# A change to a kernel

A Trainium2 kernel in raw Bass for eight cores. Each change is traced through the code before it is run; then its result is given, and at the end why.

## The inputs

From the reference program:

~~~python
D_MODEL = 1024
BATCH = 8
SEQ = 2048
DEPTH = 2
GRID_W = 64
ROPE_THETA = 10000.0
EPS = 1e-6
Q_BLOCK = 128
A_HEADS = 8
A_KV_HEADS = 2
A_HEAD_DIM = 64
B_HEADS = 8
B_NOPE_DIM = 64
B_ROPE_DIM = 32
B_V_DIM = 64
B_Q_RANK = 256
B_KV_RANK = 256
C_HEADS = 4
C_DK = 128
C_DV = 128
C_GATE_RANK = 16
C_TAU = 16.0
C_CHUNK = 64
N_BRANCH = 3
D_FF = 2816
N_EXPERTS = 8
TOP_K = 2
D_FF_EXPERT = 3584
N_DENSE = (DEPTH + 1) // 2
N_MOE = DEPTH // 2
IN_SIZES = (A_HEADS * A_HEAD_DIM, A_KV_HEADS * A_HEAD_DIM, A_KV_HEADS * A_HEAD_DIM,
            B_Q_RANK, B_KV_RANK, B_ROPE_DIM,
            C_HEADS * C_DK, C_HEADS * C_DK, C_HEADS * C_DV, C_HEADS * C_DV, C_GATE_RANK, C_GATE_RANK,
            N_BRANCH * D_MODEL)
IN_WIDTH = sum(IN_SIZES)
kernel_name = 'hybrid_gated_gqa_mla_gla_moe_encoder'
def setup_inputs(seed: int = 0) -> dict:
    key = jax.random.key(seed)
    keys = jax.random.split(key, 28)
    def nrm(i, shape, scale):
        return scale * jax.random.normal(keys[i], shape, dtype=jnp.float32)
    def gain(i, shape):
        return 1.0 + nrm(i, shape, 0.01)
    return {
        'x': nrm(0, (BATCH, SEQ, D_MODEL), 1.0),
        'w_in': nrm(1, (DEPTH, D_MODEL, IN_WIDTH), D_MODEL ** -0.5),
        'b_gate': nrm(2, (DEPTH, N_BRANCH * D_MODEL), 0.02),
        'g_mix': gain(3, (DEPTH, D_MODEL)),
        'g_a_q': gain(4, (DEPTH, A_HEAD_DIM)),
        'g_a_k': gain(5, (DEPTH, A_HEAD_DIM)),
        'g_b_q': gain(6, (DEPTH, B_Q_RANK)),
        'w_b_q_up': nrm(7, (DEPTH, B_Q_RANK, B_HEADS * (B_NOPE_DIM + B_ROPE_DIM)), B_Q_RANK ** -0.5),
        'g_b_kv': gain(8, (DEPTH, B_KV_RANK)),
        'w_b_kv_up': nrm(9, (DEPTH, B_KV_RANK, B_HEADS * (B_NOPE_DIM + B_V_DIM)), B_KV_RANK ** -0.5),
        'w_c_af_up': nrm(10, (DEPTH, C_GATE_RANK, C_HEADS * C_DK), C_GATE_RANK ** -0.5),
        'b_c_af': nrm(11, (DEPTH, C_HEADS * C_DK), 0.1),
        'w_c_ab_up': nrm(12, (DEPTH, C_GATE_RANK, C_HEADS * C_DK), C_GATE_RANK ** -0.5),
        'b_c_ab': nrm(13, (DEPTH, C_HEADS * C_DK), 0.1),
        'g_c_out': gain(14, (DEPTH, C_DV)),
        'w_pa': nrm(15, (DEPTH, A_HEADS * A_HEAD_DIM, D_MODEL), (A_HEADS * A_HEAD_DIM) ** -0.5),
        'w_pb': nrm(16, (DEPTH, B_HEADS * B_V_DIM, D_MODEL), (B_HEADS * B_V_DIM) ** -0.5),
        'w_pc': nrm(17, (DEPTH, C_HEADS * C_DV, D_MODEL), (C_HEADS * C_DV) ** -0.5),
        'w_out': nrm(18, (DEPTH, D_MODEL, D_MODEL), D_MODEL ** -0.5),
        'g_ffn': gain(19, (DEPTH, D_MODEL)),
        'w_ff_gate': nrm(20, (N_DENSE, D_MODEL, D_FF), D_MODEL ** -0.5),
        'w_ff_up': nrm(21, (N_DENSE, D_MODEL, D_FF), D_MODEL ** -0.5),
        'w_ff_down': nrm(22, (N_DENSE, D_FF, D_MODEL), D_FF ** -0.5),
        'w_router': nrm(23, (N_MOE, D_MODEL, N_EXPERTS), D_MODEL ** -0.5),
        'w_e_gate': nrm(24, (N_MOE, N_EXPERTS, D_MODEL, D_FF_EXPERT), D_MODEL ** -0.5),
        'w_e_up': nrm(25, (N_MOE, N_EXPERTS, D_MODEL, D_FF_EXPERT), D_MODEL ** -0.5),
        'w_e_down': nrm(26, (N_MOE, N_EXPERTS, D_FF_EXPERT, D_MODEL), D_FF_EXPERT ** -0.5),
        'g_final': gain(27, (D_MODEL,)),
    }
~~~

## The kernel

This version passes the check below. Parts that the changes do not touch are left out, as marked.

~~~python
import numpy as np
import concourse.bass as bass
import concourse.mybir as mybir
from concourse.bass_utils import run_bass_kernel_spmd
from contextlib import ExitStack
F32 = mybir.dt.float32
BF16 = mybir.dt.bfloat16
AF = mybir.ActivationFunctionType
ALU = mybir.AluOpType
AX = mybir.AxisListType
T = 2048
D = 1024
NT = 16
# ... lines 14 to 16 left out
NEXP = 8
DFFE = 3584
EPS = 1e-6
ENGS = ("sp", "act", "dve", "pool", "pe")
SEM_EPOCH = 30000
CAP = 608
CAPT = (CAP + 127) // 128
SLOTS = 2048
I32 = mybir.dt.int32
class Gauge:
# ... lines 27 to 31 left out
    def see(self, *aps):
        for a in aps:
            if isinstance(a, bass.AP):
                self.names.add(a.tensor.name)
        return self
    def ew(self, out, *aps, extra=0.0):
        a, b = {"act": (0.19, 0.00081), "dve": (0.16, 0.00104), "pool": (0.2, 0.0021)}.get(self.eng, (0.1, 0.001))
        n = max([x.free_size() for x in (out,) + aps if isinstance(x, bass.AP)])
        self.t += a + b * n + extra
# ... lines 41 to 51 left out
    def copy(self, out=None, in_=None):
        return self.ew(out, in_)
    def tensor_copy(self, out=None, in_=None):
        return self.ew(out, in_)
    def tensor_tensor(self, out=None, in0=None, in1=None, op=None):
        return self.ew(out, in0, in1)
    def scalar_tensor_tensor(self, out=None, in0=None, scalar=None, in1=None, op0=None, op1=None):
        return self.ew(out, in0, in1, scalar)
    def tensor_scalar(self, out=None, in0=None, scalar1=None, scalar2=None, op0=None, op1=None):
        return self.ew(out, in0, scalar1, scalar2)
    def tensor_reduce(self, out=None, in_=None, axis=None, op=None):
        return self.ew(out, in_)
    def memset(self, out, value):
        return self.ew(out)
    def reciprocal(self, out=None, in_=None):
        return self.ew(out, in_, extra=0.0054 * out.free_size())
    def dma_start(self, out=None, in_=None):
# ... lines 69 to 75 stand in the diff
    def nop(self):
        self.t += 0.05
        return self
HOP = 0.1
DMA_LAT = 2.2
DMA_KB_US = 330.0
AHEAD = 0.25
class Sched:
    def __init__(self, nc, es):
        self.nc = nc
        self.es = es
        self.ops = []
        self.last_writer = {}
# ... lines 89 to 92 left out
        self.tiles = {}
        self.top = (nc.sbuf_base + 63) // 64 * 64
        self.uid = 0
    def alloc(self, stack, name, shape, dt):
        off = self.top
        t, self.top = self.alloc_at(name, shape, dt, off)
        def free():
            self.top = off
        stack.callback(free)
        return t
    def arena(self, off):
        at = [off]
        def tile(name, shape, dt):
            t, at[0] = self.alloc_at(name, shape, dt, at[0])
            return t
        tile.at = at
        return tile
    def alloc_at(self, name, shape, dt, off):
# ... lines 111 to 115 left out
        before = set()
        for o in self.tiles.values():
            if o["lo"] < off + size and off < o["hi"]:
                before |= o["ops"]
                before |= o["before"]
        inner = set()
        for i in before:
            inner |= self.ops[i]["deps"]
        self.tiles[t.name] = dict(lo=off, hi=off + size, ops=set(), before=frozenset(before - inner))
        for n in [n for n, o in self.tiles.items() if n != t.name and off <= o["lo"] and o["hi"] <= off + size]:
            del self.tiles[n]
        return t, off + size
    def op(self, eng, fn, reads=(), writes=(), dma=None, dma_batch=False, extra=()):
        deps = set(extra)
        for k in reads:
            w = self.last_writer.get(k)
            if w is not None:
                deps.add(w)
            if isinstance(k, tuple) and k and k[0] == "ps":
                for r in self.readers.get(k, ()):
                    if self.ops[r]["eng"] != eng:
                        deps.add(r)
        for k in writes:
            w = self.last_writer.get(k)
            if w is not None:
                deps.add(w)
            for r in self.readers.get(k, ()):
                deps.add(r)
        idx = len(self.ops)
        g = Gauge(eng)
        if fn is not None:
            fn(g)
        for n in g.names:
            o = self.tiles.get(n)
            if o is not None:
                deps |= o["before"]
                o["ops"].add(idx)
        o = dict(eng=eng, fn=fn, deps=deps, dma=dma, needed=False, idx=idx, t=g.t, kb=g.kb, prio=float(idx), after=None)
        if dma is not None:
            d = self.dma_sems.setdefault(dma, dict(total=0, batch=dma_batch))
            d["total"] += 16
            o["dma_val"] = d["total"]
            o["after"] = self.dma_last.get(dma)
            self.dma_last[dma] = idx
        self.ops.append(o)
        self.eng_ops[eng].append(idx)
        for k in reads:
            self.readers.setdefault(k, []).append(idx)
        for k in writes:
            self.last_writer[k] = idx
            self.readers[k] = []
        return idx
# ... lines 168 to 172 left out
    def cond_section(self, flag_ap, flag_key, sub):
        ex = frozenset(self.sinks())
# ... lines 175 to 177 left out
    def spread(self, cuts):
        lo, hi = cuts[0], cuts[-1]
        for a, b in zip(cuts, cuts[1:]):
            total = sum(self.ops[i]["t"] for i in range(a, b)) or 1.0
            done = 0.0
# ... lines 183 to 293 left out
            d = self.dma_sems[o["dma"]]
# ... lines 295 to 299 left out
    def waits_for(self, eng, dset, wm):
# ... lines 301 to 313 left out
    def run(self, ename, eng, final_waits=()):
        wm = {}
        for idx in self.eng_ops[ename]:
            o = self.ops[idx]
            self.waits_for(eng, o["deps"], wm)
            if "cond" in o:
                flag_ap, sub, ex = o["cond"]
                v = eng.value_load(flag_ap)
                with eng.If(v > 0):
                    self.waits_for(eng, ex, dict(wm))
# ... lines 324 to 329 left out
                ins.then_inc(self.dsem[o["dma"]], 16)
# ... lines 331 to 333 left out
        self.wm = wm
# ... lines 335 to 337 left out
    def finish(self, eng):
        self.waits_for(eng, self.last, dict(self.wm))
    def emit(self, final_waits=(), subs=()):
# ... lines 341 to 349 left out
        block.sync(lambda e: self.run("sp", e, final_waits))
# ... lines 351 to 365 left out
def rope_tables():
    GRID_W = 64
    rows = T // GRID_W
    row = np.repeat(np.arange(rows, dtype=np.float32), GRID_W)
    col = np.tile(np.arange(GRID_W, dtype=np.float32), rows)
    def tabs(rot_dim):
# ... lines 372 to 375 left out
        half = rot_dim // 2
# ... lines 377 to 389 left out
def consts_pack():
    c = {}
    c["ident"] = np.eye(128, dtype=np.float32)
    blk = np.zeros((128, 128), np.float32)
# ... lines 394 to 404 left out
    c["trib"] = (same & (s[:, None] >= s[None, :])).astype(np.float32)
    c["sut"] = (s[:, None] < s[None, :]).astype(np.float32)
    names = CONST_NAMES
    return np.ascontiguousarray(np.stack([c[n] for n in names], 1)), names
# ... lines 409 to 411 left out
def pack_inputs(inp):
    out = {}
    cst, _ = consts_pack()
    out["cst"] = cst
    cosA, sinA, tabB = rope_tables()
    out["ropeA"] = np.ascontiguousarray(np.stack([cosA, sinA], 1))
    out["ropeB"] = tabB
    pk96 = rope_partner_cols(32)
    for l in range(DEPTH):
        w_in = np.asarray(inp["w_in"][l])
        vec = np.zeros((128, NVEC), np.float32)
        vec[:, V_GMIX:V_GMIX + 8] = np.asarray(inp["g_mix"][l]).reshape(8, 128).T
        vec[:, V_GFFN:V_GFFN + 8] = np.asarray(inp["g_ffn"][l]).reshape(8, 128).T
        vec[:, V_GAQ] = np.tile(np.asarray(inp["g_a_q"][l]), 2)
        vec[:, V_GAK] = np.tile(np.asarray(inp["g_a_k"][l]), 2)
        vec[:, V_GBQ:V_GBQ + 2] = np.asarray(inp["g_b_q"][l]).reshape(2, 128).T
        vec[:, V_GBKV:V_GBKV + 2] = np.asarray(inp["g_b_kv"][l]).reshape(2, 128).T
        vec[:, V_GCO] = np.asarray(inp["g_c_out"][l])
        vec[:, V_BG:V_BG + 24] = np.asarray(inp["b_gate"][l]).reshape(24, 128).T
        out[f"vec{l}"] = vec
        out[f"wA{l}"] = lhsT(w_in, np.concatenate([O_AK + np.arange(128), O_AV + np.arange(128), O_AQ + np.arange(512)]))
        z64 = np.zeros((128, 8, 64), np.float32)
        kr = lhsT(w_in, O_BKR + np.arange(32))
        krp = lhsT(w_in, O_BKR + pk96)
        out[f"wB1{l}"] = np.ascontiguousarray(np.concatenate(
            [lhsT(w_in, O_BCQ + np.arange(256)), lhsT(w_in, O_BCKV + np.arange(256)), z64, kr, krp], axis=2))
        wq = np.asarray(inp["w_b_q_up"][l])
        wq_l = np.stack([lhsT(wq, h * 96 + np.concatenate([np.arange(96), 64 + pk96])) for h in range(8)], 2)
        wkv = np.asarray(inp["w_b_kv_up"][l])
        wk_l = np.stack([lhsT(wkv, h * 128 + np.arange(64)) for h in range(8)], 2)
        wv_l = np.stack([lhsT(wkv, h * 128 + 64 + np.arange(64)) for h in range(8)], 2)
        out[f"wB2{l}"] = np.ascontiguousarray(np.concatenate(
            [wq_l.reshape(128, -1), wk_l.reshape(128, -1), wv_l.reshape(128, -1)], axis=1))
        wc = []
        for h in range(4):
            sl = np.arange(h * 128, (h + 1) * 128)
            a = np.stack([lhsT(w_in, O_CQ + sl), lhsT(w_in, O_CK + sl), lhsT(w_in, O_CG + sl)], 2)
            b = lhsT(w_in, O_CV + sl)
            wc.append(np.concatenate([a.reshape(128, -1), b.reshape(128, -1)], 1))
        out[f"wC{l}"] = np.ascontiguousarray(np.stack(wc, 0))
        z16 = np.zeros((128, 8, 16), np.float32)
        out[f"wCg{l}"] = np.ascontiguousarray(np.concatenate(
            [lhsT(w_in, O_CAF + np.arange(16)), z16, lhsT(w_in, O_CAB + np.arange(16)), z16], 2))
        up = np.zeros((128, 4, 2, 128), np.float32)
# ... lines 456 to 463 left out
        out[f"wCup{l}"] = np.ascontiguousarray(up.reshape(128, -1))
        wps = [np.asarray(inp[n][l]) for n in ("w_pa", "w_pb", "w_pc")]
        wm = []
        for j in range(8):
            cj = np.arange(j * 128, (j + 1) * 128)
            for br in range(3):
                a = lhsT(wps[br], cj).reshape(128, -1)
                gts = lhsT(w_in, O_GATE + br * 1024 + cj).reshape(128, -1)
                wm.append(np.concatenate([a, gts], 1))
        out[f"wM{l}"] = np.ascontiguousarray(np.stack(wm, 0))
        wo = np.asarray(inp["w_out"][l])
        out[f"wO{l}"] = lhsT(wo, None)
    def gu_pack(wg, wu):
        blocks = []
        for g in range(wg.shape[1] // 256):
            parts = []
            for w in (wg, wu):
                parts.append(np.stack([lhsT(w, np.arange((2 * g + c) * 128, (2 * g + c + 1) * 128)) for c in range(2)], 1).reshape(128, -1))
            blocks.append(np.concatenate(parts, 1))
        return np.stack(blocks, 0)
    out["wF"] = np.ascontiguousarray(gu_pack(np.asarray(inp["w_ff_gate"][0]), np.asarray(inp["w_ff_up"][0])))
    out["wFd"] = np.ascontiguousarray(np.asarray(inp["w_ff_down"][0]).reshape(11, 2, 128, 1024).transpose(0, 2, 1, 3))
    out["wE"] = np.ascontiguousarray(np.concatenate(
        [gu_pack(np.asarray(inp["w_e_gate"][0][e]), np.asarray(inp["w_e_up"][0][e])) for e in range(NEXP)], 0))
    out["wEd"] = np.ascontiguousarray(np.asarray(inp["w_e_down"][0]).reshape(NEXP, 7, 4, 128, 2, 512).transpose(0, 4, 1, 3, 2, 5).reshape(NEXP, 2, 7, 128, 2048))
    out["wR"] = lhsT(np.asarray(inp["w_router"][0]), None)
    gains = [np.asarray(inp["g_mix"][0]), np.asarray(inp["g_ffn"][0]), np.asarray(inp["g_mix"][1]), np.asarray(inp["g_ffn"][1]), np.asarray(inp["g_final"])]
# ... lines 491 to 502 stand in the diff
    pass
def build_program(shapes):
    nc = bass.Bass("TRN2", target_bir_lowering=False)
    dr = {}
    for name, shp in shapes.items():
        dr[name] = nc.dram_tensor(name, list(shp), F32, kind="ExternalInput").ap()
# ... lines 509 to 519 stand in the diff
        sbt = S.alloc
        P = lambda name, shape, dt=F32: sbt(es, name, shape, dt)
        psall = es.enter_context(nc.psum_tensor("ps", [128, 4096], F32))
        ps = [psall[:, i * 512:(i + 1) * 512] for i in range(8)]
        rr = {}
        def psb(pool, banks):
            i = rr.get(pool, 0)
            rr[pool] = i + 1
            b = banks[i % len(banks)]
            return ps[b], ("ps", b)
        ALLB = [0, 1, 2, 3, 4, 5, 6, 7]
        PJ = [0, 1, 2, 3]
# ... lines 532 to 534 left out
        ssq = P("ssq", [128, NT])
# ... lines 536 to 544 left out
        CI = {n: i for i, n in enumerate(CONST_NAMES)}
# ... lines 546 to 548 left out
        cload("sp", cst[:], dr["cst"][:, :, :], "cst")
        for l in range(DEPTH):
            cload("sp", vec[l][:], dr[f"vec{l}"][:, :], ("vec", l))
# ... lines 552 to 558 left out
        rtm = sbt(hs, "rtm", [128, 4 * NT], F32)
        meta = sbt(hs, "meta", [128, NT, 2, 4], I32)
        cload("sp", rtm[:], dr["rtm"][:, :], "rtm")
        S.op("dve", lambda e: e.memset(meta[:], 0), writes=["meta"])
        S.op("dve", lambda e: e.tensor_copy(out=meta[:, :, :, 0:2], in_=rtm[:].rearrange("p (t q f) -> p t q f", t=NT, q=2)),
             reads=["rtm", "meta"], writes=["meta"])
        hT = sbt(hs, "hT", [128, 8, T], BF16)
# ... lines 566 to 575 left out
        def TT(tt):
            return slice(tt * 128, (tt + 1) * 128)
        def h_reads(tb):
            return [("hT", tt) for tt in range(4 * tb, 4 * tb + 4)]
        def load_gain(tile, i):
            C.gain = g = tile("gain", [128, D], F32)
            S.op("sp", lambda e: e.dma_start(out=g[:], in_=dr["gains"][i]), writes=["gain"], dma="gain")
        def token_rms(xt, xkey, tt):
            sq = C.sq[tt % 2]
            S.op("act", lambda e: e.activation(out=sq[:], in_=xt, func=AF.Square, accum_out=ssq[:, tt:tt + 1]),
                 reads=xkey if isinstance(xkey, list) else [xkey], writes=[("sq", tt % 2), ("ssq", tt)])
            S.op("act", lambda e: e.activation(out=ssq[:, tt:tt + 1], in_=ssq[:, tt:tt + 1], func=AF.Ln, bias=epsb[:, 0:1], scale=1.0 / D),
# ... lines 588 to 590 left out
        def token_scale(out, okey, xt, xkey, tt):
            g = C.gain
            S.op("dve", lambda e: e.scalar_tensor_tensor(out=out, in0=xt, scalar=ssq[:, tt:tt + 1], in1=g[:], op0=ALU.mult, op1=ALU.mult),
                 reads=(xkey if isinstance(xkey, list) else [xkey]) + [("ssq", tt), "gain"], writes=okey if isinstance(okey, list) else [okey])
        def to_hT(hb, hkey, tt, banks):
            p, pk = psb("tr", banks)
            pb = p.bitcast(BF16)
            def fn(e):
                ins = None
                for c in range(8):
                    ins = e.transpose(pb[:, TT(c)], hb[:, TT(c)], cstb[:, CI["ident"], :])
                return ins
            S.op("pe", fn, reads=[hkey, "cstb"], writes=[pk])
            S.op("act", lambda e: e.copy(out=hT[:, :, TT(tt)], in_=pb.rearrange("p (c t) -> p c t", c=8)), reads=[pk], writes=[("hT", tt)])
        def residual_begin(src, nbuf=4):
            C.xsrc = src
            for tt in range(nbuf - 1):
                residual_load(tt)
        def residual_load(tt):
            if tt < NT:
                s = tt % 4
                S.op("sp", lambda e, src=C.xsrc, xt=C.xr[s]: e.dma_start(out=xt[:], in_=dr[src][TT(tt), :]), reads=[("dram", C.xsrc, tt)],
                     writes=[("xr", s)], dma=f"xr{s}")
        def residual_add(po, pks, tt, dst):
            s = tt % 4
# ... lines 616 to 622 stand in the diff
        with ExitStack() as ph:
            load_gain(lambda *a: sbt(ph, *a), 0)
            C.sq = [sbt(ph, "sq", [128, D], BF16) for _ in range(2)]
            C.xr = [sbt(ph, "xr", [128, D], F32) for _ in range(4)]
            hb = [sbt(ph, "hb", [128, D], BF16) for _ in range(2)]
            mt0 = sbt(ph, "mt0", [128, 128, 4], I32)
            S.op("dve", lambda e: e.memset(mt0[:], 0), writes=["mt0"])
            spare = sbt(ph, "spare", [128, 128], F32)
            S.op("sp", lambda e: e.dma_start(out=spare[:], in_=dr["spare"][:, :]), writes=["spare"], dma="spare")
            S.op("dve", lambda e: e.tensor_copy(out=mt0[:, :, 1:2], in_=spare[:].unsqueeze(2)), reads=["spare", "mt0"], writes=["mt0"])
            residual_begin("x")
            for tt in range(NT):
                residual_load(tt + 3)
                xt, xkey = C.xr[tt % 4], ("xr", tt % 4)
                token_rms(xt[:], xkey, tt)
                token_scale(hb[tt % 2][:], ("hb", tt % 2), xt[:], xkey, tt)
                to_hT(hb[tt % 2], ("hb", tt % 2), tt, ALLB)
            S.op("sp", lambda e: e.dma_start(out=dr["mt"].rearrange("(p a) f -> p a f", p=128), in_=mt0[:]), reads=["mt0"], writes=["mt"], dma="mt0")
        for l in range(DEPTH):
            with ExitStack() as mixph:
                C.yT = [sbt(mixph, f"y{b}T", [128, 4, T], BF16) for b in range(3)]
# ... lines 644 to 656 left out
        S.emit(final_waits=[("sp", n) for n in S.dma_sems if n.startswith("yout")], subs=[sub])
    return nc
def attn_block(C, scale, k_ap, kkey, q, qkey, v_ap, vkey, PT, pk, middle=None):
    S, ps = C.S, C.ps
    acc, acck = ps[4], ("ps", 4)
    for kp in range(NT // 2):
# ... lines 663 to 671 left out
        def av(e, kp=kp, p_i=p_i):
            e.matmul(acc[:], v_ap(2 * kp), PT[p_i][:, 0:512], start=(kp == 0), stop=False)
            return e.matmul(acc[:], v_ap(2 * kp + 1), PT[p_i][:, 512:1024], start=False, stop=(kp == NT // 2 - 1))
# ... lines 675 to 680 left out
def attn_pair(C, par, num, den, nm, out, okey):
    S, acc, acck = C.S, C.ps[4], ("ps", 4)
    vr = slice(par * 64, par * 64 + 64)
    sr = slice((1 - par) * 64, (1 - par) * 64 + 64)
    S.op("dve", lambda e: e.tensor_copy(out=den[vr, :], in_=acc[sr, :]), reads=[acck], writes=[("den" + nm, par)])
    S.op("dve", lambda e: e.tensor_copy(out=num[vr, :], in_=acc[vr, :]), reads=[acck], writes=[("num" + nm, par)])
    if par == 1:
        dk = [("den" + nm, 0), ("den" + nm, 1)]
        S.op("dve", lambda e: e.reciprocal(out=den[:], in_=den[:]), reads=dk, writes=dk)
        S.op("pool", lambda e: e.tensor_tensor(out=out, in0=num[:], in1=den[:], op=ALU.mult),
             reads=dk + [("num" + nm, 0), ("num" + nm, 1)], writes=[okey])
# ... lines 692 to 694 left out
def mixer_A(C, l):
    S, dr, hT, vec, cstb, psb, sbt = C.S, C.dr, C.hT, C.vec, C.cstb, C.psb, C.sbt
    CI, TB, epsb = C.CI, C.TB, C.epsb
    yaT = C.yT[0]
    with ExitStack() as ph:
        C.abase = S.top
        wkv = sbt(ph, "wAkv", [128, 8, 256], BF16)
        wq = sbt(ph, "wAq", [128, 8, 256], BF16)
        kz = [[sbt(ph, "kz", [128, T], BF16) for _ in range(2)] for _ in range(2)]
        V = sbt(ph, "Va", [128, NT, 2, 192], BF16)
# ... lines 705 to 714 left out
        C.pt_rr = [0, 0]
        blk = cstb[:, CI["blk64"], :]
# ... lines 717 to 720 left out
        def norm_rope(w, wkey, tb, gcol):
            S.op("sp", lambda e: e.dma_start(out=rope[:], in_=dr["ropeA"][:, :, TB(tb)]), writes=["ropeA"], dma="ropeA")
            p1, p1k = one_bank(C)
# ... lines 724 to 726 left out
            p2, p2k = one_bank(C)
# ... lines 728 to 775 left out
def mixer_B(C, l):
    S, dr, hT, vec, psb, sbt = C.S, C.dr, C.hT, C.vec, C.psb, C.sbt
    TB, epsb, ones256 = C.TB, C.epsb, C.ones256
    ybT = C.yT[1]
    PJ = C.PJ
    with ExitStack() as ph:
# ... lines 782 to 788 left out
        with ExitStack() as ph1:
# ... lines 790 to 795 left out
            for tb in range(NB):
                for which in range(2):
# ... lines 798 to 800 left out
                    for c in range(2):
                        p1, p1k = psb("pj", PJ)
# ... lines 803 to 809 left out
                    p2, p2k = psb("pj", PJ)
# ... lines 811 to 817 left out
                    for c in range(2):
                        p1, p1k, si = pp[c]
# ... lines 820 to 831 left out
        over = S.arena(first)
# ... lines 833 to 838 left out
        C.pt_rr = [0, 0]
# ... lines 840 to 880 left out
def mixer_C(C, l, ph):
    S, nc, dr, hT, vec, cst, cstb, sbt, ps = C.S, C.nc, C.dr, C.hT, C.vec, C.cst, C.cstb, C.sbt, C.ps
# ... lines 883 to 920 left out
    for h in range(4):
# ... lines 922 to 924 left out
        for gi in range(NB):
# ... lines 926 to 940 left out
        def prologue(d, gi, pb_, part):
# ... lines 942 to 954 left out
            if part == 1:
# ... lines 956 to 967 left out
                col = 63 if d == 0 else 0
# ... lines 969 to 981 left out
            if part == 2:
                for ch_ in range(2):
                    rmask = cst[:, CI["trif"], 63:64] if ch_ == 0 else cst[:, CI["trib"], 64:65]
                    src = ps[5].bitcast(BF16)[:, 0:512]
                    dst = kd[ch_][:].rearrange("p a b -> p (a b)")
# ... lines 987 to 1002 left out
        def chain(d, gi, pb_, first, after_tile=None):
# ... lines 1004 to 1009 left out
            tiles = list(range(gi * 4, gi * 4 + 4))
            ob = 6
            po, pok = ps[ob], ("ps", ob)
# ... lines 1013 to 1055 left out
        for k_, (d, gi, first) in enumerate(steps):
            if k_ + 1 < len(steps):
                nd, ngi, npb = steps[k_ + 1][0], steps[k_ + 1][1], (k_ + 1) % 2
                prologue(nd, ngi, npb, 0)
                chain(d, gi, k_ % 2, first, after_tile=lambda ti, nd=nd, ngi=ngi, npb=npb: prologue(nd, ngi, npb, ti + 1) if ti < 3 else None)
            else:
                chain(d, gi, k_ % 2, first)
        for gi in range(NB):
            S.op("act", lambda e, gi=gi: e.activation(out=sqo, in_=oT[:, TB(gi)], func=AF.Square), reads=[("oT", gi)], writes=["sp"])
            C.mm(ps[5][:], [(ones128[:], sqo)], reads=["ones128", "sp"], writes=[("ps", 5)])
            S.op("act", lambda e: e.activation(out=rso[:], in_=ps[5][:], func=AF.Ln, bias=epsb[:, 0:1], scale=1.0), reads=[("ps", 5), "eps"], writes=["eb"])
            S.op("act", lambda e: e.activation(out=rso[:], in_=rso[:], func=AF.Exp, scale=-0.5), reads=["eb"], writes=["eb"])
            C.mm(ps[6][:], [(wl[:, k, 2, :], hT[:, k, TB(gi)]) for k in range(8)], reads=["wCh"] + C.h_reads(gi), writes=[("ps", 6)])
            S.op("act", lambda e: e.activation(out=sgo, in_=ps[6][:], func=AF.Silu), reads=[("ps", 6)], writes=["eg"])
            S.op("dve", lambda e, gi=gi: e.scalar_tensor_tensor(out=oT[:, TB(gi)], in0=oT[:, TB(gi)], scalar=vec[l][:, V_GCO:V_GCO + 1], in1=rso[:],
                                                             op0=ALU.mult, op1=ALU.mult), reads=[("oT", gi), "eb", ("vec", l)], writes=[("oT", gi)])
            S.op("dve", lambda e, gi=gi, h=h: e.tensor_tensor(out=ycT[:, h, TB(gi)], in0=oT[:, TB(gi)], in1=sgo, op=ALU.mult),
                 reads=[("oT", gi), "eg"], writes=[("y2T", h, gi)])
def merge_out(C, l):
    S, dr, hT, vec, sbt, psb, TB = C.S, C.dr, C.hT, C.vec, C.sbt, C.psb, C.TB
    yT = C.yT
    low, high = S.arena(S.top), S.arena(C.abase)
    mT = low("mT", [128, 8, T], BF16)
    C.wbase = low.at[0]
# ... lines 1080 to 1083 left out
    wm = [high("wm", [128, 1536], BF16) for _ in range(3)]
    wo = high("wo", [128, 8, D], BF16)
    C.sq = [high("sq", [128, D], BF16) for _ in range(2)]
    C.xr = [high("xr", [128, D], F32) for _ in range(4)]
    C.load_gain(high, 2 * l + 1)
    if True:
        if True:
            ykeys = [[k_ for k_ in S.last_writer if isinstance(k_, tuple) and k_[0] == f"y{br}T"] for br in range(3)]
            pi = 0
            si = 0
            def piece_dma(n):
                S.op("pool", lambda e, n=n: e.dma_start(out=wm[n % 3][:], in_=dr[f"wM{l}"][n]),
                     writes=[("wm", n % 3)], dma=f"wm{n % 3}")
# ... lines 1097 to 1099 left out
            for j in range(8):
                for br in range(3):
                    w_i = pi % 3
                    pi += 1
                    wp = wm[w_i][:, 0:512].rearrange("p (k m) -> p k m", k=4)
                    wgt = wm[w_i][:, 512:1536].rearrange("p (k m) -> p k m", k=8)
                    bcol = V_BG + br * 8 + j
                    for tb in range(NB):
                        pg, pgk = psb("mg", [0, 1, 2, 3])
                        C.mm(pg[:], [(wgt[:, k, :], hT[:, k, TB(tb)]) for k in range(8)], reads=[("wm", w_i)] + C.h_reads(tb), writes=[pgk])
                        pp, ppk = psb("mp", [4, 5, 6, 7])
                        C.mm(pp[:], [(wp[:, k, :], yT[br][:, k, TB(tb)]) for k in range(4)], reads=[("wm", w_i)] + ykeys[br], writes=[ppk])
# ... lines 1112 to 1119 left out
                        else:
                            S.op("dve", lambda e, pp=pp, s_i=s_i: e.tensor_tensor(out=tm[s_i][:], in0=pp[:], in1=sg[s_i][:], op=ALU.mult),
                                 reads=[ppk, ("sg", s_i)], writes=[("tm", s_i)])
                            if br == 1:
                                S.op("pool", lambda e, s_i=s_i, tb=tb: e.tensor_tensor(out=acc[:, tb, :], in0=acc[:, tb, :], in1=tm[s_i][:], op=ALU.add),
                                     reads=[("macc", tb), ("tm", s_i)], writes=[("macc", tb)])
                            else:
                                S.op("pool", lambda e, s_i=s_i, tb=tb, j=j: e.tensor_tensor(out=mT[:, j, TB(tb)], in0=acc[:, tb, :], in1=tm[s_i][:], op=ALU.add),
# ... lines 1128 to 1131 left out
        if l == 1:
            route_alloc(C, S.arena(C.wbase), high)
        else:
            hb = [high("hb", [128, D], BF16) for _ in range(2)]
        pend = []
        def close(tt):
            if l == 0:
                C.to_hT(hb[tt % 2], ("hb", tt % 2), tt, [4, 5, 6, 7])
            else:
                route_tile(C, tt)
        for tt in range(NT):
            b0 = (tt % 2) * 2
# ... lines 1144 to 1150 stand in the diff
            else:
                C.token_scale(C.h32[tt % 2][:], ("h32", tt % 2), xt[:], xkey, tt)
                route_cast(C, tt)
            pend.append(tt)
            if len(pend) > 1:
                close(pend.pop(0))
        while pend:
            close(pend.pop(0))
        if l == 1:
            route_count(C)
def swiglu_chunk(C, w, c, rhs, rkeys, segs, banks, out, okeys):
    S = C.S
# ... lines 1163 to 1172 left out
    for i, (a, b) in enumerate(segs):
        s_i = C.ffi % 3
        C.ffi += 1
        sg = C.sgf[s_i]
        pg, pu = pk[i], pk[n + i]
        S.op("act", lambda e, pg=pg, sg=sg, m=b - a: e.activation(out=sg[:, 0:m], in_=pg[0][:, 0:m], func=AF.Silu), reads=[pg[1]], writes=[("sgf", s_i)])
        S.op("dve", lambda e, pu=pu, sg=sg, m=b - a, a=a, b=b: e.tensor_tensor(out=out(a, b), in0=pu[0][:, 0:m], in1=sg[:, 0:m], op=ALU.mult),
             reads=[pu[1], ("sgf", s_i)], writes=[okeys[i]])
def ffn_dense(C):
    S, dr, sbt, hT, TT = C.S, C.dr, C.sbt, C.hT, C.TT
    NC = DFF // 128
    if True:
        low, mid = S.arena(S.top), S.arena(C.wbase)
        aT = low("aT", [128, NC, 1024], BF16)
        wf = [mid("wf", [128, 4096], BF16) for _ in range(3)]
        wd = S.arena(S.nc.sbuf_top - NC * D * 2)("wd", [128, NC, D], BF16)
        C.sq = [low("sq", [128, D], BF16) for _ in range(2)]
# ... lines 1190 to 1195 stand in the diff
        pend = []
        def close():
            while pend:
                tt = pend.pop(0)
                C.to_hT(hb[tt % 2], ("hb", tt % 2), tt, [0, 1, 2, 3])
        wi = 0
        for hf in range(2):
            base = hf * 1024
            for g in range(NC // 2):
                s = wi % 3
                wi += 1
                S.op("pool", lambda e, s=s, g=g: e.dma_start(out=wf[s][:], in_=dr["wF"][g]), writes=[("wf", s)], dma=f"wf{s}")
# ... lines 1208 to 1210 left out
                for c in range(2):
                    ch = 2 * g + c
                    swiglu_chunk(C, lambda v, c, k, wv=wv: wv[:, v, c, k, :], c, lambda k, a, b, base=base: hT[:, k, base + a:base + b],
                                 [("wf", s)] + C.h_reads(2 * hf) + C.h_reads(2 * hf + 1), [(0, 512), (512, 1024)], [0, 1, 2, 3],
                                 lambda a, b, ch=ch: aT[:, ch, a:b], [("aT", ch, 0), ("aT", ch, 1)])
                    close()
            for tl in range(8):
                tt = hf * 8 + tl
                b0 = 4 + (tt % 2) * 2
                def fn(e, b0=b0, tl=tl):
                    ins = None
                    for c in range(NC):
                        for half in range(2):
                            ins = e.matmul(C.ps[b0 + half], aT[:, c, TT(tl)], wd[:, c, half * 512:(half + 1) * 512], start=(c == 0), stop=(c == NC - 1))
                    return ins
                S.op("pe", fn, reads=[("wd", g) for g in range(NC // 2)] + [("aT", c, tl // 4) for c in range(NC)], writes=[("ps", b0), ("ps", b0 + 1)])
                close()
                xt, xkey = C.residual_add(C.psall[:, b0 * 512:b0 * 512 + D], [("ps", b0), ("ps", b0 + 1)], tt, "x2")
                C.token_rms(xt[:], xkey, tt)
                C.token_scale(hb[tt % 2][:], ("hb", tt % 2), xt[:], xkey, tt)
                pend.append(tt)
        close()
def route_alloc(C, low, high):
    S, dr = C.S, C.dr
    f = lambda n, s, dt=F32: high(n, s, dt)
    C.h32 = [low("h32", [128, D], F32) for _ in range(2)]
    C.hbr = [f("hbr", [128, D], BF16) for _ in range(3)]
    C.idx = [f("idx", [128, NT], I32) for _ in range(2)]
    C.h32T = [low("h32T", [128, 8, 128], F32) for _ in range(2)]
    C.wr = f("wr", [128, 8, 8])
    C.rt = f("rt", [128, 16])
    C.lgT = f("lgT", [128, 512])
    C.mcum = f("mcum", [128, NT + 1, NEXP], BF16)
    for n in ("lg", "lg2", "t8", "mk1", "mk2", "M", "slot", "sM", "sX", "W", "W2"):
        C.__dict__["r_" + n] = f("r_" + n, [128, 4, NEXP])
    C.r_Mb = f("r_Mb", [128, 4, NEXP], BF16)
    for n in ("m1", "m2", "tm", "w1", "w2", "lo", "hi"):
        C.__dict__["r_" + n] = f("r_" + n, [128, 4])
    S.op("sp", lambda e: e.dma_start(out=C.wr[:], in_=dr["wR"][:, :, :]), writes=["wR"], dma="wR")
    S.op("sp", lambda e: e.dma_start(out=C.rt[:], in_=dr["rt"][:, :]), writes=["rt"], dma="rt")
    S.op("dve", lambda e: e.memset(C.mcum[:, 0, :], 0.0), writes=[("mcum", 0)])
def route_cast(C, tt):
    S, hb, k = C.S, C.hbr[tt % 3], ("hbr", tt % 3)
    S.op("pool", lambda e: e.tensor_copy(out=hb[:], in_=C.h32[tt % 2][:]), reads=[("h32", tt % 2)], writes=[k])
    S.op("sp", lambda e: e.dma_start(out=C.dr["h3"][C.TT(tt), :], in_=hb[:]), reads=[k], writes=[("h3", tt)], dma=f"h3{tt % 3}")
def route_tile(C, tt):
    S, TT, cst, CI = C.S, C.TT, C.cst, C.CI
    h, hT_ = C.h32[tt % 2], C.h32T[tt % 2]
    def tr(e):
        ins = None
        for c in range(8):
            ins = e.transpose(C.psall[:, 2048 + c * 128:2048 + (c + 1) * 128], h[:, TT(c)], cst[:, CI["ident"], :])
        return ins
    S.op("pe", tr, reads=[("h32", tt % 2), "cst"], writes=[("ps", 4), ("ps", 5)])
    S.op("act", lambda e: e.copy(out=hT_[:], in_=C.psall[:, 2048:3072].rearrange("p (c t) -> p c t", c=8)), reads=[("ps", 4), ("ps", 5)], writes=[("h32T", tt % 2)])
    j = tt % 4
    def lgf(e):
        ins = None
        for c in range(8):
            ins = e.matmul(C.ps[6][0:8, TT(j)], C.wr[:, c, :], hT_[:, c, :], start=(c == 0), stop=(c == 7))
# ... lines 1271 to 1274 left out
def route_batch(C, b):
    S = C.S
    R = C.__dict__
    V = lambda n: R["r_" + n][:]
    bc = lambda n: R["r_" + n][:].unsqueeze(2).to_broadcast([128, 4, NEXP])
    k = lambda *n: ["r_" + x for x in n]
    def tt_(out, a, bb, op, reads, bcast=False):
# ... lines 1282 to 1326 left out
    S.op("dve", lambda e: e.tensor_scalar(out=C.idx[0][:, ix], in0=V("lo"), scalar1=65536.0, scalar2=None, op0=ALU.add), reads=k("lo"), writes=[("idx", 0, b)])
    S.op("dve", lambda e: e.tensor_copy(out=C.idx[1][:, ix], in_=V("hi")), reads=k("hi"), writes=[("idx", 1, b)])
    S.op("dve", lambda e: e.tensor_tensor(out=V("w1"), in0=V("w2"), in1=C.ones1[:, 0:4], op=ALU.add), reads=k("w2") + ["ones1"], writes=k("w1"))
# ... lines 1330 to 1333 left out
    tt_("W", "W", "W2", ALU.add, [])
    for q, (s, v) in enumerate((("sX", "lo"), ("sM", "hi"))):
        tt_("t8", s, v, ALU.is_equal, [], True)
        tt_("t8", "t8", "W", ALU.mult, [])
        S.op("dve", lambda e, q=q: e.tensor_reduce(out=C.meta[:, ix, q, 2:3].bitcast(F32).rearrange("p a b -> p (a b)"), in_=V("t8"), axis=AX.X, op=ALU.add),
             reads=k("t8") + ["meta"], writes=[("meta", q, b)])
    for j in range(4):
        tt = 4 * b + j
        for q in range(2):
            S.op("pool", lambda e, tt=tt, q=q: e.indirect_dma_start(out=C.dr["mt"], out_offset=bass.IndirectOffsetOnAxis(ap=C.idx[q][:, tt:tt + 1], axis=0),
                                                                    in_=C.meta[:, tt, q, :], in_offset=None),
                 reads=[("idx", q, b), ("meta", q, b), "meta", "mt"], writes=[("mtw", tt, q)], dma="mts", dma_batch=True)
def route_count(C):
    S = C.S
    S.op("pe", lambda e: e.matmul(C.ps[7][:, 0:8], C.onesb[:], C.mcum[:, NT, :], start=True, stop=True), reads=["onesb", ("mcum", NT)], writes=[("ps", 7)])
    S.op("dve", lambda e: e.tensor_reduce(out=C.r_m1[:, 0:1], in_=C.ps[7][:, 0:8], axis=AX.X, op=ALU.max), reads=[("ps", 7)], writes=["r_m1"])
    S.op("dve", lambda e: e.tensor_scalar(out=C.flag[:], in0=C.r_m1[:, 0:1], scalar1=float(CAP), scalar2=None, op0=ALU.is_gt), reads=["r_m1"], writes=["flag"])
def expert_tokens(C, S, ex, row0, n, ps_keys, banks):
    dr, TT = C.dr, C.TT
    full, rest = n // 128, n % 128
    r0 = ex * SLOTS + row0
    m = C.wm % 2
    C.wm += 1
    mt = C.mtab[m]
    rd = ["mt"] + [("mtw", tt, q) for tt in range(NT) for q in range(2)]
    S.op("sp", lambda e: e.dma_start(out=mt[:, 0:full, :], in_=dr["mt"][r0:r0 + full * 128, :].rearrange("(a p) f -> p a f", p=128)),
         reads=rd, writes=[("mtab", m)], dma=f"mtab{m}")
    if rest:
        S.op("sp", lambda e: e.dma_start(out=mt[0:rest, CAPT - 1, :], in_=dr["mt"][r0 + full * 128:r0 + n, :]), reads=rd, writes=[("mtabr", m)], dma=f"mtabr{m}")
    out = []
    for i in range((n + 127) // 128):
        w = min(128, n - i * 128)
        S.op("pool", lambda e, i=i, w=w, col=i if w == 128 else CAPT - 1: e.indirect_dma_start(out=C.xs[0:w, i, :], out_offset=None, in_=dr["h3"],
                                                         in_offset=bass.IndirectOffsetOnAxis(ap=mt[0:w, col, 0:1], axis=0)),
             reads=[("mtab" if w == 128 else "mtabr", m)] + [("h3", tt) for tt in range(NT)], writes=[("xs", i)], dma=f"xs{i}")
        def one(i=i, w=w):
            p, pk = C.psb(ps_keys, banks)
            pb = p.bitcast(BF16)
            def fn(e):
                ins = None
                for c in range(8):
                    ins = e.transpose(pb[:, c * 128:c * 128 + w], C.xs[0:w, i, TT(c)], C.cstb[0:w, C.CI["ident"], 0:w])
# ... lines 1376 to 1378 left out
            dst = C.xgT[:, :, i * 128:i * 128 + w]
            if i % 2:
                S.op("act", lambda e: e.copy(out=dst, in_=src), reads=[pk], writes=[("xgT", i)])
            else:
                S.op("dve", lambda e: e.tensor_copy(out=dst, in_=src), reads=[pk], writes=[("xgT", i)])
# ... lines 1384 to 1394 left out
def expert_block(C, S, ex, m, n, segs, hook=lambda name, i: None):
    dr, TT = C.dr, C.TT
    NC = DFFE // 128
    nt = (n + 127) // 128
    wd = [min(128, n - i * 128) for i in range(nt)]
    saved, C.S = C.S, S
    for g in range(NC // 2):
        n_ = C.wi
        C.wi += 1
        s = n_ % 3
        if n_ >= C.ahead[0]:
            load_gu(C, S, ex * 14 + g, s)
        wv = C.wgu[s][:].rearrange("p (v c k m) -> p v c k m", v=2, c=2, k=8)
        for c in range(2):
            ch = 2 * g + c
            swiglu_chunk(C, lambda v, c, k, wv=wv: wv[:, v, c, k, :], c, lambda k, a, b: C.xgT[:, k, a:b],
                         [("wgu", s)] + [("xgT", i) for i in range(nt)], segs, [5, 6, 7, 0, 1, 2, 3, 4],
# ... lines 1412 to 1417 stand in the diff
            n_ = C.wj
            C.wj += 1
            s = n_ % 5
            if n_ >= C.ahead[1]:
                load_dn(C, S, ex * 14 + half * 7 + q, s)
            wv = C.wdn[s][:].rearrange("p (c m) -> p c m", c=4)
            def fn(e, q=q, wv=wv, bk=bk):
                ins = None
                for c in range(4):
                    for i in range(nt):
                        ins = e.matmul(C.ps[bk[i]][0:wd[i], :], C.aT[:, 4 * q + c, i * 128:i * 128 + wd[i]], wv[:, c, :], start=(q == 0 and c == 0), stop=(q == NC // 4 - 1 and c == 3))
                return ins
            S.op("pe", fn, reads=[("wdn", s)] + [("aT", 4 * q + c, i) for c in range(4) for i in range(len(segs))], writes=[("ps", b) for b in bk])
            hook("p2", half * 7 + q)
        for i in range(nt):
            y_i = C.yi % 4
            C.yi += 1
            yst = C.yst[y_i]
            w = wd[i]
            col = i if w == 128 else CAPT - 1
            sc, rd = C.mtab[m][0:w, col, 2:3].bitcast(F32), [("ps", bk[i]), ("mtab" if w == 128 else "mtabr", m)]
            if i % 2:
                S.op("act", lambda e, yst=yst, b=bk[i], sc=sc, w=w: e.activation(out=yst[0:w, :], in_=C.ps[b][0:w, :], func=AF.Copy, scale=sc), reads=rd, writes=[("yst", y_i)])
            else:
# ... lines 1442 to 1486 stand in the diff
    ts, m = expert_tokens(C, S, 0, 0, CAP, "tr", [0, 1, 2, 3])
    for t in ts:
        t()
    segs = [(0, CAP // 2), (CAP // 2, CAP)]
    for ex in range(NEXP):
        nxt, nm = [], [0]
        def hook(name, i, ex=ex, nxt=nxt, nm=nm):
            if name == "p1" and i == 8 and ex + 1 < NEXP:
                ts, nm[0] = expert_tokens(C, S, ex + 1, 0, CAP, "tr", [5, 6, 7])
# ... lines 1496 to 1519 stand in the diff
        S.op("sp", lambda e, xt=xt, tt=tt: e.dma_start(out=C.y_out[TT(tt), :], in_=xt), reads=xk, dma=f"yout{tt % 4}")
# ... lines 1521 to 1528 stand in the diff
        while row < SLOTS:
            n = min(512, SLOTS - row)
            ts, m = expert_tokens(C, S2, ex, row, n, "tr", [5, 6, 7])
            for t in ts:
                t()
# ... lines 1534 to 1543 stand in the diff
    x = np.asarray(inputs["x"], dtype=np.float32)
    packed = pack_inputs(inputs)
    shapes = {k: v.shape for k, v in packed.items()}
    shapes["x"] = (T, D)
    nc = build_program(shapes)
    in_maps = []
    for b in range(8):
        m = dict(packed)
        m["x"] = np.ascontiguousarray(x[b])
        in_maps.append(m)
    res = run_bass_kernel_spmd(nc, in_maps, core_ids=list(range(8)))
    return np.stack([np.asarray(res.results[b]["y"], dtype=np.float32) for b in range(8)], 0)
~~~

## The check

Each version is built for the chip and then run in the instruction-level simulator with its race detector on. The run must end, and the outputs must be finite and agree with the reference within bounds. A version can fail by a data race, a semaphore race, a deadlock, NaN or inf, wrong values, a read of memory that it has not written, or a refusal by the build. The simulator fills memory that was never written with NaN and refuses most reads of bytes that still belong to an earlier tile.

## Change 1, to the kernel above

~~~diff
--- before.py
+++ after.py
@@ -69,7 +69,7 @@
         self.t += 1.0 if self.eng == "pool" else 0.06
         self.kb += in_.nbytes() / 1024 if isinstance(in_, bass.AP) else 0
         return self.see(out, in_)
-    def indirect_dma_start(self, out=None, out_offset=None, in_=None, in_offset=None):
+    def indirect_dma_start(self, out=None, out_offset=None, in_=None, in_offset=None, compute_op=None):
         self.t += 1.2
         self.kb += (in_ if in_offset is None else out).nbytes() / 1024
         return self.see(out if out_offset is None else out_offset.ap, in_ if in_offset is None else in_offset.ap)
@@ -491,12 +491,12 @@
     out["gains"] = np.ascontiguousarray(np.broadcast_to(np.stack(gains, 0)[:, None, :], (5, 128, 1024)).astype(np.float32))
     rt = np.concatenate([np.arange(8) * SLOTS, 8 - np.arange(8)]).astype(np.float32)
     tok = np.arange(NT)[None, :] * 128 + np.arange(128)[:, None]
-    rtm = np.stack([np.stack([tok, tok], -1), np.stack([tok, tok + T], -1)], 2).reshape(128, -1)
+    rtm = np.broadcast_to(tok[:, :, None], (128, NT, 4)).reshape(128, -1)
     out["rtm"] = np.ascontiguousarray(rtm.astype(np.float32))
     row = np.arange(NEXP * SLOTS)
     slot = row % SLOTS
-    piece = np.where(slot < CAP, slot // 128, CAPT + (slot - CAP) // 128)
-    out["spare"] = np.ascontiguousarray((2 * T + row // SLOTS * (CAPT + SLOTS // 128) + piece).reshape(128, 128).astype(np.float32))
+    spare = np.where(slot < CAP, slot, (slot - CAP) % 512)
+    out["spare"] = np.ascontiguousarray((T + spare).reshape(128, 128).astype(np.float32))
     out["rt"] = np.ascontiguousarray(np.broadcast_to(rt, (128, 16)))
     return out
 class Ctx:
@@ -509,11 +509,10 @@
     y_out = nc.dram_tensor("y", [T, D], F32, kind="ExternalOutput").ap()
     dr["x1"] = nc.dram_tensor("x1", [T, D], F32, kind="Internal").ap()
     dr["x2"] = nc.dram_tensor("x2", [T, D], F32, kind="Internal").ap()
-    dr["x3"] = nc.dram_tensor("x3", [T, D], F32, kind="Internal").ap()
     dr["h3"] = nc.dram_tensor("h3", [T, D], BF16, kind="Internal").ap()
     dr["mt"] = nc.dram_tensor("mt", [NEXP * SLOTS, 4], I32, kind="Internal").ap()
     for half in range(2):
-        dr[f"yt{half}"] = nc.dram_tensor(f"yt{half}", [2 * T + 256, 512], F32, kind="Internal").ap()
+        dr[f"xh{half}"] = nc.dram_tensor(f"xh{half}", [T + CAPT * 128, 512], F32, kind="Internal").ap()
     es = ExitStack()
     with es:
         S = Sched(nc, es)
@@ -616,7 +615,12 @@
             xt = C.xr[s]
             residual_load(tt + 3)
             S.op("dve", lambda e: e.tensor_tensor(out=xt[:], in0=xt[:], in1=po, op=ALU.add), reads=list(pks) + [("xr", s)], writes=[("xr", s)])
-            S.op("sp", lambda e: e.dma_start(out=dr[dst][TT(tt), :], in_=xt[:]), reads=[("xr", s)], writes=[("dram", dst, tt)], dma=f"xw{s}")
+            if dst == "xh":
+                for half in range(2):
+                    S.op("sp", lambda e, half=half: e.dma_start(out=dr[f"xh{half}"][TT(tt), :], in_=xt[:, half * 512:half * 512 + 512]), reads=[("xr", s)],
+                         writes=[("xh", half, tt)], dma=f"xw{half}_{s}")
+            else:
+                S.op("sp", lambda e: e.dma_start(out=dr[dst][TT(tt), :], in_=xt[:]), reads=[("xr", s)], writes=[("dram", dst, tt)], dma=f"xw{s}")
             return xt, ("xr", s)
         C = Ctx()
         C.__dict__.update(locals())
@@ -1144,7 +1148,7 @@
             po = C.psall[:, b0 * 512:b0 * 512 + D]
             for half in range(2):
                 C.mm(C.ps[b0 + half], [(mT[:, k, C.TT(tt)], wo[:, k, half * 512:(half + 1) * 512]) for k in range(8)], reads=["wo"] + [("mT", k, tt // 4) for k in range(8)], writes=[("ps", b0 + half)])
-            xt, xkey = C.residual_add(po, [("ps", b0), ("ps", b0 + 1)], tt, "x1" if l == 0 else "x3")
+            xt, xkey = C.residual_add(po, [("ps", b0), ("ps", b0 + 1)], tt, "x1" if l == 0 else "xh")
             C.token_rms(xt[:], xkey, tt)
             if l == 0:
                 C.token_scale(hb[tt % 2][:], ("hb", tt % 2), xt[:], xkey, tt)
@@ -1190,6 +1194,12 @@
         C.xr = [low("xr", [128, D], F32) for _ in range(4)]
         hb = [low("hb", [128, D], BF16) for _ in range(2)]
         C.sgf = [mid("sgf", [128, 512], F32) for _ in range(3)]
+        zero = mid("zero", [128, 512], F32)
+        S.op("dve", lambda e: e.memset(zero[:], 0.0), writes=["zero"])
+        for half in range(2):
+            for a in range(CAPT):
+                S.op("sp", lambda e, half=half, a=a: e.dma_start(out=dr[f"xh{half}"][T + a * 128:T + a * 128 + 128, :], in_=zero[:]), reads=["zero"],
+                     writes=[("xhs", half, a)], dma="xhs", dma_batch=True)
         C.ffi = 0
         C.load_gain(low, 2)
         C.residual_begin("x1")
@@ -1412,6 +1422,8 @@
                          lambda a, b, ch=ch: C.aT[:, ch, a:b], [("aT", ch, i) for i in range(len(segs))])
         hook("p1", g)
     C.S = saved
+    blk = C.blk = C.blk + 1
+    before = [[("xh", half, tt) for tt in range(NT)] + [("xhs", half, a) for a in range(CAPT)] + [("xa", 1 - blk % 2, i, half) for i in range(CAPT)] for half in range(2)]
     for half in range(2):
         bk = [(half * 5 + i) % 8 for i in range(nt)]
         for q in range(NC // 4):
@@ -1442,45 +1454,29 @@
                 S.op("dve", lambda e, yst=yst, b=bk[i], sc=sc, w=w: e.tensor_scalar(out=yst[0:w, :], in0=C.ps[b][0:w, :], scalar1=sc, scalar2=None, op0=ALU.mult),
                      reads=rd, writes=[("yst", y_i)])
             S.op("pool", lambda e, yst=yst, col=col, half=half, w=w: e.indirect_dma_start(
-                out=dr[f"yt{half}"], out_offset=bass.IndirectOffsetOnAxis(ap=C.mtab[m][0:w, col, 1:2], axis=0), in_=yst[0:w, :], in_offset=None),
-                reads=[("yst", y_i), ("mtab" if w == 128 else "mtabr", m)], writes=[("yt", ex, i, half)], dma=f"yst{y_i}")
+                out=dr[f"xh{half}"], out_offset=bass.IndirectOffsetOnAxis(ap=C.mtab[m][0:w, col, 1:2], axis=0), in_=yst[0:w, :], in_offset=None, compute_op=ALU.add),
+                reads=[("yst", y_i)] + before[half] + [ ("mtab" if w == 128 else "mtabr", m)], writes=[("xa", blk % 2, i, half)], dma=f"yst{y_i}")
 def moe(C):
     S, dr, sbt, TT = C.S, C.dr, C.sbt, C.TT
     ph = C.es.enter_context(ExitStack())
-    base = S.top
     C.xgT = sbt(ph, "xgT", [128, 8, CAPT * 128], BF16)
     C.xs = sbt(ph, "xs", [128, CAPT, D], BF16)
     C.sgf = [sbt(ph, "sgf", [128, 512], F32) for _ in range(3)]
     C.wgu = [sbt(ph, "wgu", [128, 4096], BF16) for _ in range(3)]
-    ntail = (S.top - base) // 2048
     C.yst = [sbt(ph, "yst", [128, 512], F32) for _ in range(4)]
     C.mtab = [sbt(ph, "mtab", [128, CAPT, 4], I32) for _ in range(2)]
     C.wdn = [sbt(ph, "wdn", [128, 2048], BF16) for _ in range(5)]
     C.aT = sbt(ph, "aT", [128, DFFE // 128, CAP], BF16)
     C.xres = sbt(ph, "xres", [128, NT, D], F32)
+    done = [[("xa", q, i, half) for q in range(2) for i in range(CAPT)] + [("xhs", half, a) for a in range(CAPT)] for half in range(2)]
     C.sq = [sbt(ph, "sq", [128, D], BF16) for _ in range(2)]
-    ygt = [sbt(ph, "ygt", [128, 512], F32) for _ in range(4)]
     C.load_gain(lambda *a: sbt(ph, *a), 4)
-    C.wi = C.wj = C.yi = C.ffi = C.wm = 0
+    C.wi = C.wj = C.yi = C.ffi = C.wm = C.blk = 0
     C.ahead = (3, 5)
-    gi = [0]
-    def combine(tt, q, half, tiles, nm):
-        s = gi[0] % len(tiles)
-        gi[0] += 1
-        t = tiles[s][:]
+    def xload(tt, half):
         cs = slice(half * 512, half * 512 + 512)
-        S.op("sp", lambda e: e.dma_start(out=t, in_=dr[f"yt{half}"][q * T + tt * 128:q * T + tt * 128 + 128, :]),
-             reads=[("yt", ex, i, half) for ex in range(NEXP - 1 + q) for i in range(CAPT)], writes=[(nm, s)], dma=f"{nm}_{s}")
-        S.op("dve", lambda e: e.tensor_tensor(out=C.xres[:, tt, cs], in0=t, in1=C.xres[:, tt, cs], op=ALU.add),
-             reads=[(nm, s), ("xres", tt, half)], writes=[("xres", tt, half)])
-    def xload(tt):
-        S.op("sp", lambda e: e.dma_start(out=C.xres[:, tt, :], in_=dr["x3"][TT(tt), :]), reads=[("dram", "x3", tt)], writes=[("xres", tt, 0), ("xres", tt, 1)],
-             dma="xres", dma_batch=True, extra=[S.last_writer[("aT", 2 * (tt // 2), 0)]])
-    tail = []
-    def tail_tiles():
-        over = S.arena(base)
-        tail.extend(over("ytl", [128, 512], F32) for _ in range(ntail))
-        gi[0] = 0
+        S.op("sp", lambda e: e.dma_start(out=C.xres[:, tt, cs], in_=dr[f"xh{half}"][TT(tt), :]), reads=[("xh", half, tt)] + done[half],
+             writes=[("xres", tt, half)], dma=f"xres{half}_{tt}")
     load_first(C, S)
     sub = overflow(C)
     S.cond_section(C.flag[0:1, 0:1], "flag", sub)
@@ -1496,24 +1492,13 @@
                 nxt.extend(ts)
             if name == "p2" and i < 5 and nxt:
                 nxt.pop(0)()
-            if ex == NEXP - 2 and name == "p1":
-                for tt in (2 * i, 2 * i + 1):
-                    if tt < NT:
-                        xload(tt)
-            if ex == NEXP - 1 and name == "p1" and i >= 2:
-                for half in range(2):
-                    combine(i - 2, 0, half, ygt, "ygt")
-            if ex == NEXP - 1 and name == "p2" and i < 4:
-                for half in range(2):
-                    combine(12 + i, 0, half, ygt, "ygt")
             if ex == NEXP - 1 and name == "p2" and i == 7:
-                tail_tiles()
                 for tt in range(NT):
-                    combine(tt, 1, 0, tail, "ytl")
+                    xload(tt, 0)
         expert_block(C, S, ex, m, CAP, segs, hook)
         m = nm[0]
     for tt in range(NT):
-        combine(tt, 1, 1, tail, "ytl")
+        xload(tt, 1)
         xt, xk = C.xres[:, tt, :], [("xres", tt, 0), ("xres", tt, 1)]
         C.token_rms(xt, xk, tt)
         C.token_scale(xt, xk, xt, xk, tt)
@@ -1521,8 +1506,8 @@
     return sub
 def overflow(C):
     S2 = Sched(C.nc, C.es)
-    keep = (C.wi, C.wj, C.yi, C.ffi, C.wm, C.rr.copy(), C.ahead)
-    C.wi = C.wj = C.yi = C.ffi = C.wm = 0
+    keep = (C.wi, C.wj, C.yi, C.ffi, C.wm, C.blk, C.rr.copy(), C.ahead)
+    C.wi = C.wj = C.yi = C.ffi = C.wm = C.blk = 0
     C.ahead = (0, 0)
     for ex in range(NEXP):
         row = CAP
@@ -1534,10 +1519,10 @@
             expert_block(C, S2, ex, m, n, [(0, n)])
             row += n
     load_first(C, S2)
-    C.wi, C.wj, C.yi, C.ffi, C.wm = keep[:5]
+    C.wi, C.wj, C.yi, C.ffi, C.wm, C.blk = keep[:6]
     C.rr.clear()
-    C.rr.update(keep[5])
-    C.ahead = keep[6]
+    C.rr.update(keep[6])
+    C.ahead = keep[7]
     return S2
 _CACHE = {}
 def kernel(**inputs):
~~~

### Trace

**Step 1. The diff in order.**
- `Gauge.indirect_dma_start` accepts `compute_op`.
- `rtm`: both destination columns become the token number.
- `spare`: unused slots point at rows T to T+607.
- DRAM: `x3`, `yt0`, `yt1` go; `xh0`, `xh1` of [2688, 512] F32 come.
- `residual_add`: for "xh", two half-row DMAs with semaphores `xw{half}_{s}`.
- `merge_out`: destination "x3" becomes "xh".
- `ffn_dense`: tile `zero` (2048 B) and ten DMAs into rows T to T+639, batch semaphore `xhs`.
- `expert_block`: counter `blk`, list `before`, scatter with `compute_op=ALU.add`, keys `("xa", parity, i, half)`.
- `moe`: `ygt`, the tail tiles and `combine` go; `xload(tt, half)` loads after the scatters, semaphores `xres{half}_{tt}`.
- `overflow`: saves and resets `blk`.

**Step 2. Host tables.** `tok` is [128, 16]. The broadcast to (128, 16, 4) reshapes to 64 columns, matching `rtm` [128, 4*NT]. The device view is `t q f`, so columns 0 and 1 are both the token for q=0 and q=1. Both experts of a token therefore add into that token's row, and column 2 still carries the weight.

Spare at slot 0 is row 2048, at 607 it is 2655. Slot 608 gives 2048, slot 1119 gives 2559, slot 1120 gives 2048 again. The maximum, 2655, lies under the 2688 rows of `xh`. Reshape (128, 128) matches `(p a)` for the 16384 rows of `mt`.

**Step 3. Does one scatter name a row twice?** The Trainium skill's DMA page says duplicates in one indirect accumulate lose additions. An expert holds a token at most once, because its two choices are different experts. Slots 0..127 that are unused give 2048..2175, all different. The last tile has w=96, slots 512..607, rows 2560..2655. In overflow, blocks start at 608, 1120 and 1632 with n=512, 512, 416; each covers residues 0..511 or fewer once. Indices are unique within a tile and also across the tiles of a block, and real rows lie below 2048. So tiles of one block may be in flight together.

**Step 4. Is every accumulate ordered after the previous block's?** The same page says a read-modify-write beside another access of its bytes loses writes unless the completion semaphore is waited on.

- Block 1 (ex 0), blk=1: `before` reads parity 0, not written; it also reads all `("xh", half, tt)` and `("xhs", half, a)`. It writes parity 1 for i=0..4.
- Block 2: reads parity 1 for five i, so each scatter waits for all five of block 1 in that half. It writes parity 0.
- Block 3: reads parity 0 (block 2); its writes to parity 1 also wait for block 2's scatters, as readers.
- Block 8 (ex 7): reads parity 1 from block 7 and writes parity 0.

The chain has no gap. The two halves are different DRAM tensors. In overflow nt is 4 for n=512 and also for 416, so i=4 is never written there and each newer block covers all of its predecessor.

**Step 5. Overflow beside the main chain.** `S2` is a separate `Sched`, so its keys do not reach the main scatters. Entry is covered by `ex = frozenset(self.sinks())` with `self.waits_for(eng, ex, dict(wm))`. The new xh and xhs DMAs have no reader before that point, so they should be among the sinks; the body of `sinks` is left out. Exit rests on `finish`, which waits for `self.last`; where it is called is left out as well. No printed line shows an in-flight leak. `blk` is saved as `keep[5]`, `rr` moves to `keep[6]`, `ahead` to `keep[7]`; the tuple order matches.

**Step 6. Who fills `xh` before the first add?** Rows 0..2047 come from `residual_add` in layer 1, columns `half*512` to `half*512+512` of `xt`. tt=0 uses slot 0, tt=7 slot 3, tt=15 slot 3. Both DMAs register as readers of `("xr", s)`, so the reload of that slot waits for both. Each has its own semaphore per half and slot, so two flights do not share a count. Rows 2048..2687 get zeros from five 128-row DMAs per half. The batch semaphore totals 160. Zero weights on unused slots therefore add 0 to finite numbers.

**Step 7. Does `zero` live long enough, and does it fit?** Its DMAs pass through `see`, so later tiles over those bytes inherit them in `before`. In mid: wf 24576, sgf 6144, zero 2048, total 32768 from `C.wbase`. The distance to `wd` cannot be formed exactly, since the persistent allocations are partly left out. An estimate: the MoE tiles plus the old `ygt` take 196000 B above the persistent base P and did fit, so P ≤ top-196000. With hT and its neighbours about 33.5 KB, the three y tensors 49152 and mT 32768, mid ends near P+148224 ≤ top-47776, below `wd` at top-45056. The estimate assumes no other allocation under `merge_out`'s `S.top`. In the low arena, 45056+4096+16384+4096+4096 = 73728 is unchanged.

**Step 8. Final loads.** The hook p2 with i=7 fires at half=1, q=0, after half 0's five scatters of ex 7 were recorded. `done[0]` names both parities, so `xload(tt, 0)` waits for blocks 7 and 8 of half 0; earlier ones follow through step 4. `xload(tt, 1)` runs after `expert_block` returns, hence after half 1's scatters. Is `xres` free of earlier tiles when loaded? The DMA's output name pulls in the tile's `before`; the removed `extra` pointed at expert work, and `xres` does not overlap `aT`. `token_rms` at tt reads both keys, each freshly written. Nothing printed still reads `x3`.

**Step 9. Queues and semaphores.** The last SP loads wait for Pool scatters, whose `mtab` loads SP has already issued, so no cycle closes. Pool waits for block k-1's scatters before block k's; those need only earlier work. Semaphores: added 32+8+1 = 41; removed 1+4+25 = 30 (ntail = 51200/2048 = 25). Growth is 11; the full total is not printed.

**Step 10. Legality.** The accumulate is issued by `pool`, which the DMA page requires. Source and destination are F32, rows 2048 B. The offset operand stays column 1 of `mtab`, int32. The skill does not give the builder's keyword, so `compute_op` remains a small risk. Loop variables are bound by default arguments or by function locals of `xload`; `m` is a parameter.

**Step 11. Weighing.** No fault was found. The riskiest new access is the read-modify-write of `xh` rows shared by two experts; it is closed by `("xa", 1 - blk % 2, i, half)` in `before`, with unique rows from `T + spare`. What remains is the unseen end of the conditional section, the semaphore total and the keyword. A pass is expected.

Verdict before the run: it passes the check (chance of passing: 82 in 100).

### Result

The version passed the check. It also gave the right result on a Trainium2 chip.

## Why change 1 passed

A near version failed with a semaphore race:

~~~text
SemaphoreRace: Activation (I-12215) waits for semaphore $180 d_xres0_0 >= 16, which can be met by SP (I-1324) (incremented it to 16) and also by SP (I-1332) (incremented it to 32): on hardware the wait may pass after either.
~~~

From that version to this one:

~~~diff
--- before.py
+++ after.py
@@ -1477,5 +1477,5 @@
         cs = slice(half * 512, half * 512 + 512)
         S.op("sp", lambda e: e.dma_start(out=C.xres[:, tt, cs], in_=dr[f"xh{half}"][TT(tt), :]), reads=[("xh", half, tt)] + done[half],
-             writes=[("xres", tt, half)], dma=f"xres{half}_{tt % 8}")
+             writes=[("xres", tt, half)], dma=f"xres{half}_{tt}")
     load_first(C, S)
     sub = overflow(C)
~~~

The place where it could most easily have broken is the burst of final loads. The hook calls `xload(tt, 0)` for all 16 tiles, and no printed dependency makes one load wait for the one eight tiles before it: each writes its own `("xres", tt, half)`, and their reads name no other `xres` load. SP can therefore have several in flight.

In the near version `dma=f"xres{half}_{tt % 8}"` gives tiles 0 and 8 of half 0 one semaphore, `d_xres0_0`. The message says that Activation's wait for 16 can be met by SP I-1324 or by I-1332, likely the loads of tiles 0 and 8. The Square pass of `token_rms` on tile 0 could then start before its own data landed. The passing line, `dma=f"xres{half}_{tt}"`, gives each of the 32 loads its own semaphore, so 16 can mean only that load. The rule is in the message, and the Trainium skill's DMA page supports it: one semaphore per in-flight slot, because partial counts of two DMAs add up.

The other risk, accumulates into shared rows of `xh`, is held by `("xa", 1 - blk % 2, i, half)` in `before`, with distinct rows inside a block. A kernel without that key was not run.

The trace in hindsight. Steps 3 and 4 decided the forecast: distinct rows inside a block, and a full wait between blocks. Step 6 applied the one-semaphore-per-flight rule to the `xw` stores, but step 8 never applied it to the `xres` loads; step 9 only counted their 32 semaphores.

Step 5 is false in "so they should be among the sinks": for tiles 0 to 11 the `xh` stores have a dependent, the load of tile tt+4 into the same `xr` slot. The order then passes through that load. Step 5 also rested on the left-out `sinks` body and the unseen call of `finish`; step 7 on an estimate of space. The pass settles the keyword, the space and the semaphore total for this build. It does not show whether the overflow section was entered.

To carry over. When loads that shared one batch semaphore, waited on for its total, become DMAs that are each waited on separately, check that no two of them that can be in flight together share a semaphore; distinct destinations alone order nothing.
